# A change to a kernel

A Trainium2 kernel in raw Bass. Each change is traced through the code before it is run; then its result is given, and at the end why.

## The inputs

From the reference program:

~~~python
D_MODEL = 1024
BATCH = 1
SEQ = 512
DEPTH = 2
HEAD_DIM = 64
HEADS_A = 8
VDIM_A = 2 * HEAD_DIM
WIDTH_A = HEADS_A * VDIM_A
DILATED_GROUPS = ((128, 1), (512, 4), (2048, 16))
N_GROUPS_B = 3
HEADS_PER_GROUP_B = 4
HEADS_B = N_GROUPS_B * HEADS_PER_GROUP_B
WIDTH_B = HEADS_PER_GROUP_B * HEAD_DIM
D_FF = 4 * D_MODEL
ROPE_THETA = 500000.0
ROT_FRACTION = 4
Q_BLOCK = 128
EPS = 1e-6
NEG_INF = -1e30
Q_A_COLS = HEADS_A * 2 * HEAD_DIM
K_A_COLS = HEADS_A * 2 * HEAD_DIM
V_A_COLS = HEADS_A * VDIM_A
QKV_B_COLS = HEADS_B * HEAD_DIM
GATE_COLS = 2 * D_MODEL
IN_COLS = Q_A_COLS + K_A_COLS + V_A_COLS + 3 * QKV_B_COLS + GATE_COLS
IN_SPLITS = (
    Q_A_COLS,
    Q_A_COLS + K_A_COLS,
    Q_A_COLS + K_A_COLS + V_A_COLS,
    Q_A_COLS + K_A_COLS + V_A_COLS + QKV_B_COLS,
    Q_A_COLS + K_A_COLS + V_A_COLS + 2 * QKV_B_COLS,
    Q_A_COLS + K_A_COLS + V_A_COLS + 3 * QKV_B_COLS,
)
DEPTH_2 = 1
GRID_W = 64
CTX_LEN = 256
N_MOD = 6
MLA_HEADS = 4
MLA_NOPE = 128
def setup_inputs(seed=0):
    out = dict(first_inputs(seed))
    for name, value in second_inputs(seed + 1).items():
        if name != "x":
            out[name + "_2"] = value
    return out
def setup_inputs(seed=0):
    import zlib
    import numpy as np
    out = dict(_drawn_inputs(seed))
    spreads = {}
    factors = {'norm_mix_g': 8.0,
     'norm_mlp_g': 2.691,
     'qk_gain_a': 8.0,
     'lambda_a': 8.0,
     'subln_g_a': 8.0,
     'qk_gain_b': 8.0,
     'gate_bias': 8.0,
     'ctx_2': 6.885,
     'c_ctx_2': 3.566,
     'b_ada_2': 8.0,
     'g_norm1_2': 32.764,
     'g_cq_2': 47.748,
     'w_uq_2': 4.277,
     'g_ckv_2': 56.733,
     'g_qn_2': 42.21,
     'g_kn_2': 45.189,
     'conv_qk_2': 21.878,
     'b_igate_2': 64.0,
     'b_fgate_2': 4.682,
     'g_mlstm_2': 64.0,
     'g_norm2_2': 64.0}
    for name, (base, spread) in spreads.items():
        noise = np.random.default_rng([zlib.crc32(name.encode()), seed]).standard_normal(out[name].shape)
        drawn = base * np.exp(spread * noise) if base else spread * noise
        out[name] = __import__('jax').numpy.asarray(drawn.astype(out[name].dtype))
    for name, factor in factors.items():
        out[name] = (out[name] * factor).astype(out[name].dtype)
    return out
~~~

## The kernel

This version passes the check below. Parts that the changes do not touch are left out, as marked.

~~~python
from contextlib import ExitStack, contextmanager
import numpy as np
import concourse.bass as bass
from concourse import mybir
F32 = mybir.dt.float32
F32R = mybir.dt.float32r
I32 = mybir.dt.int32
U32 = mybir.dt.uint32
BF16 = mybir.dt.bfloat16
ACT = mybir.ActivationFunctionType
ALU = mybir.AluOpType
X = mybir.AxisListType.X
P = 128
D = 1024
KB = D // P
T = 512
TB = T // P
CTX = 256
# ... lines 19 to 27 left out
BANK = 512
# ... lines 29 to 46 left out
HI, LO = 0, 1
PASSES = ((HI, HI), (HI, LO), (LO, HI))
class Steps:
# ... lines 50 to 58 left out
    def again(self):
        self.eng.sem_clear(self.done)
        self.n = 0
# ... lines 62 to 64 left out
def stage(nc, *names):
    with ExitStack() as ctx:
        sems = [ctx.enter_context(nc.semaphore(n)) for n in names]
        with nc.Block(no_gpsimd_drain=True) as block:
            yield (block, *sems)
        for first, end in runs(s.num for s in sems):
            nc.sync.sem_clear(range(first, end))
# ... lines 72 to 80 left out
def bank(ps, i, n=BANK):
    return ps[:, i * BANK:i * BANK + n]
# ... lines 83 to 92 left out
A_FIRST, B_FIRST = 24, 88
# ... lines 94 to 113 left out
ENTRY_BANK = 3
# ... lines 115 to 183 left out
def mix_stage(nc, M, V, E, d, layer, norm):
# ... lines 185 to 192 left out
    with stage(nc, *names) as (block, *sems):
        raw_here = sems[:RAWS]
        (hi_done, lo_dve, lo_pool, tile_used, unit_done, freed_even, freed_odd, squared, summed,
# ... lines 196 to 199 left out
         next_here1, next_here2, next_here3, next_high, next_low, act_done, dve_done) = sems[RAWS:]
        next_here = (next_here0, next_here1, next_here2, next_here3)
        g_col, scale_col, shift_col = norm
        sums = bank(M.ps, ENTRY_BANK)
# ... lines 204 to 260 left out
        def _(pe):
# ... lines 262 to 352 left out
            for j in range(HALVES):
                first = A_FIRST if j < B_FIRST else B_FIRST
# ... lines 355 to 457 left out
        def _(act):
# ... lines 459 to 464 left out
            def square(m):
                u = OUT_UNIT + m
                act.wait_ge(freed[u % 2], u // 2 + 1)
                if m >= 3:
                    act.wait_ge(sq_added, m - 3 if m > 3 else 1)
                act.activation(squares[m % 3], M.x[:, m], ACT.Square).then_inc(sq_made, 1)
# ... lines 471 to 483 left out
            def unit_first(u):
                kind, part, which, b = unit_kind(u)
# ... lines 486 to 495 left out
                if which == 2:
                    if kind == "B" and b == 0:
                        act.wait_ge(valued, 16 * part + 16)
# ... lines 499 to 515 left out
            def unit_back(u):
                kind, part, which, b = unit_kind(u)
                act.wait_ge(qk_turned, qk_count(u) + 1)
                if kind == "B" and b == 0:
                    act.wait_ge(valued, 16 * part + 16)
# ... lines 521 to 587 left out
            for j in range(HALVES + 1):
                first = A_FIRST if j <= B_FIRST else B_FIRST
# ... lines 590 to 661 left out
        def _(dve):
# ... lines 663 to 678 left out
            def unit_rope(u):
                if not is_qk(u):
                    return
                kind, part, which, b = unit_kind(u)
# ... lines 683 to 713 left out
            def b_peak(n):
# ... lines 715 to 717 left out
                elif n == 0:
# ... lines 719 to 759 left out
            def late_sum(n):
# ... lines 761 to 763 left out
                dve.tensor_tensor_reduce(V.late[:, :], V.late[:, :], V.late_row[:, :], 1.0, 0.0, ALU.mult,
                                         ALU.add, accum_out=M.mod[:, SOON + n, 0:1]).then_inc(late_used, 1)
                if n == late_sums - 1:
                    dve.wait_ge(late_used, late_sums)
                    at, wide = COLS["ada_b"]
                    step(dve.tensor_tensor(M.mod[:, SOON:wide, 0], M.mod[:, SOON:wide, 0], M.cols[:, at + SOON:at + wide],
# ... lines 770 to 774 left out
            entry_rows(dve, step, M, V.norm, sums, shift_col, root, h_scaled, h_plain, h_high, h_ready)
# ... lines 776 to 835 left out
            for m in range(KB):
# ... lines 837 to 844 left out
                elif m == 0:
# ... lines 846 to 849 left out
            for m in range(KB):
                u = OUT_UNIT + m
                dve.wait_ge(unit_done, u + 1)
                dve.scalar_tensor_tensor(M.x[:, m], proj(u), M.mod[:, 2 * KB + m, 0:1], M.x[:, m], ALU.mult,
# ... lines 854 to 856 left out
                elif m < 7:
                    low_next(m - 3)
def add_squares(pool, squares, total, sq_made, sq_added, tiles=range(1, KB - 1)):
    for m in tiles:
        pool.wait_ge(sq_made, m + 1)
        if m > 1:
            pool.wait_ge(sq_added, m - 1)
        pool.tensor_tensor(total, squares[0] if m == 1 else total, squares[m % 3], ALU.add).then_inc(sq_added, 1)
def sum_squares(pe, M, out, squares, total, sq_made, sq_added):
    pe.wait_ge(sq_added, KB - 2)
    pe.matmul(out, M.ones[:, :], total, start=True, stop=False)
    pe.wait_ge(sq_made, KB)
    pe.matmul(out, M.ones[:, :], squares[(KB - 1) % 3], start=False, stop=True)
def entry_places(nc, name, base, offset):
    def at(part, start, *shape):
        return nc.alloc_sbuf_tensor_at(f"{name}_{part}", [P, *shape], F32, offset=base + 1024 * (offset + start))
# ... lines 873 to 876 left out
def entry_root(act, step, M, N, sums, root):
    step(act.activation(N.ln[:, :], sums, ACT.Ln, bias=M.eps[:, 0:1], scale=1.0 / D))
    act.activation(N.rstd[:, :], N.ln[:, :], ACT.Exp, scale=-0.5).then_inc(root, 1)
def entry_high(act, M, N, shift_col, k, scaled, h_high):
    act.wait_ge(scaled, k + 1)
    act.activation(M.H[:, HI, k], N.tmp[:, k % 2], ACT.Identity, bias=shift_col[:, k:k + 1],
                   scale=M.gs[:, k:k + 1]).then_inc(h_high, 1)
def entry_rows(dve, step, M, N, sums, shift_col, root, scaled, plain, h_high, h_ready):
    def scale(k):
# ... lines 886 to 888 left out
        dve.tensor_tensor(N.tmp[:, k % 2], M.x[:, k], N.rstd[:, :], ALU.mult).then_inc(scaled, 1)
    dve.wait_ge(root, 1)
    refine(step, dve, N.rstd[:, :], sums, 1.0 / D, N.work[:, :])
    scale(0)
    for k in range(KB):
        dve.wait_ge(scaled, k + 1)
# ... lines 895 to 912 left out
        for w, (dst, wave) in enumerate(((M.CC, M.cos16), (M.SS, M.sin16))):
            step(dve.scalar_tensor_tensor(dst[:, t], wave[:, :, :], scale,
                                          grow[:, t, w].unsqueeze(1).broadcast_to([P, TB, 16]),
                                          ALU.mult, ALU.mult))
    step(dve.tensor_copy(M.gate_bias[:, :], col("gate_bias")))
    step(dve.tensor_tensor(M.subln[:, :], col("subln"), col("lam_init")[:, 1:2], ALU.mult))
def gated_mlp_stage(nc, M, E, u_tiles, v_tiles, first, groups, side, norm, sums_bank, next_cols=None, ctx=None):
    G = 4
# ... lines 921 to 934 stand in the diff
        @block.sync
        def _(sp):
            def load_u(g, j):
                sp.dma_start(E.raw_u[:, j], u_tiles[first * G + g * G + j]).then_inc(u_here[j], 16)
            def next_u(g, j):
                sp.wait_ge(u_ready, g * G + (j + 1))
                load_u(g + 1, j)
            for j in range(G):
                load_u(1, j)
            sp.dma_start(E.raw_v, v_tiles[first]).then_inc(v_here, 16)
            if ctx is not None:
                sp.dma_start(E.ctx[:, :, :], ctx).then_inc(ctx_here, 16)
            if next_cols is not None:
# ... lines 948 to 951 left out
            sp.wait_ge(v_ready, G)
            sp.dma_start(E.raw_v, v_tiles[first + 1]).then_inc(v_here, 16)
            with sp.Fori(1, GROUPS - 2) as g:
# ... lines 955 to 958 left out
                sp.wait_ge(v_ready, g * G + G)
                sp.dma_start(E.raw_v, v_tiles[first + g + 1]).then_inc(v_here, 16)
            next_u(GROUPS - 2, 2)
            next_u(GROUPS - 2, 3)
            sp.wait_ge(v_ready, (GROUPS - 1) * G)
            sp.dma_start(E.raw_v, v_tiles[first + (GROUPS - 1)]).then_inc(v_here, 16)
        def side_tile(j):
            return side.tiles[:, j]
        def side_source(i):
            return side.w[i]
        slots = side.slots
# ... lines 970 to 972 left out
        def _(pool):
            for c, row in enumerate(side.rows):
                pool.dma_start(side.conds[c], row).then_inc(side.rows_here, 16)
            if ctx is not None:
                pool.wait_ge(ctx_here, 16)
                for k in range(KB):
                    if k:
                        pool.wait_ge(ctx_added, k)
                    to = E.ctx_sq if k else E.ctx_sum
                    pool.tensor_tensor(to[:, :], E.ctx[:, k], E.ctx[:, k], ALU.mult).then_inc(ctx_made, 1)
                    pool.wait_ge(ctx_made, k + 1)
                    if k:
                        pool.tensor_tensor(E.ctx_sum[:, :], E.ctx_sum[:, :], E.ctx_sq[:, :], ALU.add).then_inc(ctx_added, 1)
# ... lines 986 to 1002 stand in the diff
                    to = side.product[:, :]
# ... lines 1004 to 1012 stand in the diff
                for j in range(G):
                    for n, (a, b) in enumerate(PASSES):
                        last = pe.matmul(bank(M.ps, j), E.v[:, a, j, k * P:(k + 1) * P], E.h[:, b, k],
                                         start=k + n == 0, stop=k == KB - 1 and n == 2)
                    if k == KB - 1:
                        last.then_inc(u_done, 1)
        def ups(pe, g):
            for j in range(G):
                pe.wait_ge(u_ready, g * G + (j + 1))
                pe.wait_ge(activated, g * G + (j + 1))
                for k in range(KB):
                    for n, (a, b) in enumerate(PASSES):
                        last = pe.matmul(bank(M.ps, j), E.u[:, a, j % SLOTS, k * P:(k + 1) * P], E.h[:, b, k],
                                         start=k + n == 0, stop=k == KB - 1 and n == 2)
                last.then_inc(u_done, 1)
        def downs(pe, g):
            pe.wait_ge(v_ready, g * G + G)
            pe.wait_ge(coef_ready, g * G + 2 * G)
            for m in range(KB):
                pe.wait_ge(added, g * KB + (m + 1))
                for j in range(G):
                    for n, (a, b) in enumerate(PASSES):
# ... lines 1035 to 1051 stand in the diff
        def _(act):
            step = Steps(act, act_done)
            act.preload_act_table_set(LN_EXP)
            act.sem_inc(activated, G)
            act.sem_inc(u_high, G)
            entry_root(act, step, M, E.norm, sums, root)
            def high_u(g, j):
                act.wait_ge(u_here[j], g * 16)
                act.wait_ge(u_done, g * G + (G - SLOTS + j + 1))
                step(act.copy(E.u[:, HI, j % SLOTS], E.raw_u[:, j]))
                act.sem_inc(u_high, 1)
            def high_coef(g):
                act.wait_ge(v_done, g * KB + KB)
                for j in range(G):
                    act.wait_ge(scaled, g * G + (j + 1))
                    step(act.copy(E.coef[:, HI, j], E.act[:, j]))
                    act.sem_inc(coef_high, 1)
                act.wait_ge(v_here, g * 16 + 16)
# ... lines 1070 to 1076 left out
            def first_activations():
                for j in range(G):
                    act.wait_ge(u_done, G + j + 1)
                    act.wait_ge(coef_ready, j + 1)
                    step(act.activation(E.act[:, j], bank(M.ps, j), ACT.Relu))
                    act.sem_inc(activated, 1)
            def activations(g, more):
                for j in range(G):
                    high_v(j)
                    act.wait_ge(u_done, g * G + (G + j + 1))
                    act.wait_ge(coef_ready, g * G + (j + 1))
                    step(act.activation(E.act[:, j], bank(M.ps, j), ACT.Relu))
                    act.sem_inc(activated, 1)
                    if j + SLOTS < G:
                        high_u(g, j + SLOTS)
                    elif more:
                        high_u(g + 1, j + SLOTS - G)
            for k in range(KB):
                entry_high(act, M, E.norm, shift_col, k, h_scaled, h_high)
                if k in (3, 5):
                    first_high((k - 3) // 2)
            first_activations()
            step.again()
            with act.Fori(0, GROUPS - 2) as g:
                high_coef(g)
                activations(g + 1, True)
# ... lines 1103 to 1113 stand in the diff
                    act.wait_ge(sq_added, m - 3 if m > 3 else 1)
                act.activation(squares[m % 3], M.x[:, m], ACT.Square).then_inc(sq_made, 1)
        @block.vector
        def _(dve):
            step = Steps(dve, dve_done)
            dve.sem_inc(added, 4)
            dve.sem_inc(coef_ready, G)
            dve.sem_inc(u_ready, G)
            step(dve.scalar_tensor_tensor(M.gs[:, :], scale_col, 1.0, g_col, ALU.add, ALU.mult))
            dve.sem_inc(cols_used, 1)
            entry_rows(dve, step, M, E.norm, sums, shift_col, root, h_scaled, h_plain, h_high, h_ready)
            def low_u(g, j):
# ... lines 1126 to 1133 stand in the diff
            def low_v(g, j):
                dve.wait_ge(v_high, g * G + (j + 1))
                step(dve.tensor_tensor(E.v[:, LO, j], E.raw_v[:, j], E.v[:, HI, j], ALU.subtract))
                dve.sem_inc(v_ready, 1)
            def scales(g, more, beside=None):
                for j in range(G):
                    if beside is not None:
                        low_v(beside, j)
                    dve.wait_ge(activated, g * G + (G + j + 1))
                    step(dve.tensor_tensor(E.act[:, j], E.act[:, j], E.act[:, j], ALU.mult))
                    dve.sem_inc(scaled, 1)
                    if j + SLOTS < G:
# ... lines 1146 to 1159 stand in the diff
                dve.wait_ge(activated, G + j + 1)
# ... lines 1161 to 1175 stand in the diff
                dve.wait_ge(cols_here, 16)
# ... lines 1177 to 1189 stand in the diff
    SLOTS = 8
    SUMS = SOON
    ring, rows, opened = at("set_ring", 0, SLOTS, D), at("set_rows", 32, 3, D), at("set_open", 44, 3, D)
    mask, mask16 = at("set_mask", 56, TB * W_B), at("set_mask16", 68, TB * W_B, dt=BF16)
    pos, freq, ang, turns, far = (at("set_pos", 76, TB, dt=I32), at("set_freq", 77, 8), at("set_ang", 78, TB, 8),
                                  at("set_turns", 79, TB, 8), at("set_far", 80, TB))
    with stage(nc, *[f"ada_here{j}" for j in range(SLOTS)], "loaded", "ada_used", "act_done", "dve_done", "reduced",
               "cond_ready", "silu", "halved", "kept", "waves", "x_here", "sq_made", "sq_used") as (block, *s):
        ada_here, (loaded, ada_used, act_done, dve_done, reduced, cond_ready, silu, halved, kept,
                   waves, x_here, sq_made, sq_used) = s[:SLOTS], s[SLOTS:]
# ... lines 1200 to 1220 left out
        def _(pe):
            for k in range(KB):
                pe.wait_ge(sq_made, k + 1)
# ... lines 1224 to 1226 left out
        def _(dve):
            step = Steps(dve, dve_done)
# ... lines 1229 to 1234 left out
            for dst, quarter in ((M.sin16[:, :, 8:16], 0.0), (M.cos16[:, :, 0:8], 0.25)):
# ... lines 1236 to 1239 left out
                for part in TWO_PI[1:]:
                    step(dve.scalar_tensor_tensor(dst, turns[:, :, :], -part, dst, ALU.mult, ALU.add))
# ... lines 1242 to 1263 left out
        def _(act):
            step = Steps(act, act_done)
# ... lines 1266 to 1276 left out
            for k in range(KB):
                if k >= 2:
                    act.wait_ge(sq_used, k - 1)
                act.activation(sq[:, k % 2], M.x[:, k], ACT.Square).then_inc(sq_made, 1)
def mlp_places(nc, base):
    def at(name, offset, *shape, dt=F32):
        return nc.alloc_sbuf_tensor_at(name, [P, *shape], dt, offset=base + 1024 * offset)
    E = Named()
    E.slots = 2
    E.u, E.v, E.coef = (at("mlp_u", 32, 2, E.slots, D, dt=F32R), at("mlp_v", 100, 2, 4, D, dt=F32R),
                        at("mlp_coef", 64, 2, 4, T, dt=F32R))
    E.raw_u, E.raw_v, E.act = at("mlp_raw_u", 80, 4, D), at("mlp_raw_v", 48, 4, D), at("mlp_act", 148, 4, T)
    E.tiles, E.product, E.rows = at("mlp_tiles", 132, 4, D), at("mlp_product", 96, D), at("mlp_rows", 174, 2, D)
    E.raw_u, E.raw_v, E.act, E.tiles = E.raw_u[:, :, :], E.raw_v[:, :, :], E.act[:, :, :], E.tiles[:, :, :]
    E.sums = at("mlp_sums", 182, 2, KB)
    E.ctx, E.ctx_sq, E.ctx_sum = at("mlp_ctx", 160, KB, CTX), at("mlp_ctx_sq", 168, CTX), at("mlp_ctx_sum", 169, CTX)
    E.norm = entry_places(nc, "mlp_norm", base, 64)
    return E
def block_one(nc, M, d, base):
# ... lines 1296 to 1298 left out
    def mod(i):
        return M.mod[:, i * KB:(i + 1) * KB, 0]
    V, E = mix_places(nc, base), mlp_places(nc, base)
    E.h = M.H
    M.ctx = E.ctx
    for layer in range(DEPTH):
        M.mod = M.mods[layer]
        mix_stage(nc, M, V, E, d, layer, (col("g_mix"), mod(1), mod(0)))
        side = Named()
        if layer == 0:
            side.w, side.first, side.rows = d["w_ada"], 48, [M.cond_rows[0]]
        else:
            side.w, side.first, side.rows = d["w_ada2"], 0, [M.cond_rows[1], M.cond_rows[2]]
        side.slots = 4
        side.conds = [E.rows[:, c] for c in range(len(side.rows))]
        side.tiles, side.product, side.sums, side.out = E.tiles, E.product, E.sums, M.mods[layer + 1]
        side.here, side.rows_here = M.side_here[layer][0:4], M.side_here[layer][4]
        norm = col("g_mlp"), mod(4), mod(3)
        if layer == 0:
            gated_mlp_stage(nc, M, E, d["w_up"], d["w_down"], 0, FB // 4, side, norm, ENTRY_BANK, d["cols"][1])
        else:
            gated_mlp_stage(nc, M, E, d["w_up"], d["w_down"], FB // 4, FB // 4, side, norm, 1, ctx=d["ctx"])
def two_places(nc, base):
# ... lines 1322 to 1350 left out
    N.part = at("part", 60, TB, P)
# ... lines 1352 to 1369 left out
def columns_stage(nc, M, N, d):
# ... lines 1371 to 1375 left out
    def mod(i, c):
        return M.mod[:, i * KB:(i + 1) * KB, c]
# ... lines 1378 to 1381 left out
    def two(first, rows=P):
        return M.ps[0:rows, first * BANK:(first + 2) * BANK].rearrange("p (h n) -> p h n", h=2)[:, :, 0:HALF]
    def halves(x):
        return x.rearrange("p (h n) -> p h n", h=2)
    with stage(nc, "raw_here0", "raw_here1", "raw_here2", "krg_here", "first_here", "second_here", "sel_here",
               "grow_here", "late_here", "root", "scaled", "high", "h_ready", "hi_done", "lo_pool",
               "lo_dve", "tile_used", "unit_done", "copied", "gated", "rows_in", "biased", "logs", "squared", "summed",
               "rooted", "refined", "latent_done", "nat_ready", "spread", "bordered", "convolved", "opened", "conv_done",
               "v_done", "v_copied", "o_done", "o_open", "act_done", "dve_done") as (
            block, raw_here0, raw_here1, raw_here2, krg_here, first_here, second_here, sel_here,
            grow_here, late_here, root, scaled, high, h_ready, hi_done, lo_pool,
            lo_dve, tile_used, unit_done, copied, gated, rows_in, biased, logs, squared, summed,
            rooted, refined, latent_done, nat_ready, spread, bordered, convolved, opened, conv_done,
# ... lines 1395 to 1402 left out
        sums = M.ps[:, CTX:2 * BANK]
# ... lines 1404 to 1448 left out
        def _(pe):
# ... lines 1450 to 1506 left out
            for i in range(4):
                j = 7 + i
                pe.wait_ge(*lo_count(j))
                for kk in range(2):
                    k = 2 * i + kk
                    for b in range(AB):
                        last = split_sum(bank(M.ps, V_BANKS[b]), 3, lambda x: N.H[:, x, k, b * P:(b + 1) * P],
                                         lambda y: N.w[:, y, j % 3, kk * T:(kk + 1) * T], k == 0, k == KB - 1)
                        if k == KB - 1:
                            last.then_inc(v_done, 1)
# ... lines 1517 to 1535 left out
            last.then_inc(spread, 1)
# ... lines 1537 to 1559 left out
        def _(act):
# ... lines 1561 to 1574 left out
            for k in range(KB):
                act.wait_ge(scaled, k + 1)
# ... lines 1577 to 1632 left out
            for b in range(AB):
                act.wait_ge(v_done, b + 1)
# ... lines 1635 to 1642 left out
        def _(dve):
# ... lines 1644 to 1652 left out
            for k in range(KB):
# ... lines 1654 to 1657 left out
                dve.sem_inc(scaled, 1)
# ... lines 1659 to 1730 left out
            dve.wait_ge(spread, 1)
# ... lines 1732 to 1753 left out
def attend_stage(nc, M, N, d):
# ... lines 1755 to 1759 left out
    def two(first, rows=P):
# ... lines 1761 to 1769 left out
    slots = {}
# ... lines 1771 to 1784 left out
    with stage(nc, "raw_here0", "raw_here1", "raw_here2", "v_done", "v_copied", "q_done", "k_done", "q_sq", "k_sq",
# ... lines 1786 to 1825 left out
        def _(pe):
# ... lines 1827 to 1888 left out
            for b in range(AB):
                o = b if b < 4 else b + 2
                pe.matmul(bank(M.ps, o), N.ckv[:, b * P:(b + 1) * P], N.w_mla[:, 2048:2560], start=True,
                          stop=True).then_inc(v_done, 1)
# ... lines 1893 to 1948 left out
            for n in range(HEAD_STEPS):
# ... lines 1950 to 1953 left out
                pe.wait_ge(scaled, n + 1)
# ... lines 1955 to 1968 left out
            pe.wait_ge(taken, slots["o", 2] + 1)
# ... lines 1970 to 1982 left out
            pe.wait_ge(taken, slots["o", 3] + 1)
            project(0, [KB - 1])
            project(1, [KB - 1])
            for m in range(2, KB):
                pe.wait_ge(w_low, m + 1)
                if m >= 4:
                    pe.wait_ge(added, m - 3)
# ... lines 1990 to 1992 left out
        def _(act):
# ... lines 1994 to 2011 left out
            def out_high(h):
                o = slot_bank("o", h)
                act.wait_ge(filled, slots["o", h] + 1)
# ... lines 2015 to 2030 left out
            for b in range(AB):
                act.wait_ge(v_done, b + 1)
# ... lines 2033 to 2067 left out
            def square(m):
                act.wait_ge(added, m + 1)
                if m >= 3:
                    act.wait_ge(sq_added, m - 3 if m > 3 else 1)
                act.activation(squares[m % 3], M.x[:, m], ACT.Square).then_inc(sq_made, 1)
# ... lines 2073 to 2098 left out
        def _(dve):
# ... lines 2100 to 2106 left out
            def open_combo(c):
                way, h = combo(c)
                o = slot_bank("a", c)
                dve.wait_ge(filled, slots["a", c] + 1)
# ... lines 2111 to 2114 left out
            def weighs(c, b):
# ... lines 2116 to 2120 left out
                dve.wait_ge(filled, slots["s", c, b] + 1)
# ... lines 2122 to 2126 left out
            def close_combo(c):
# ... lines 2128 to 2132 left out
                sums = nd[:, :, :, P]
# ... lines 2134 to 2207 left out
            for n in range(HEAD_STEPS):
# ... lines 2209 to 2212 left out
                dve.sem_inc(scaled, 1)
# ... lines 2214 to 2224 left out
            for m in range(KB):
# ... lines 2226 to 2229 left out
                dve.sem_inc(added, 1)
# ... lines 2231 to 2246 left out
    Q.first, Q.z = at("first", 110, TB, H), at("z", 110.25, TB, H)
# ... lines 2248 to 2261 left out
    Q.coef, Q.weight = at("coef", 150, 2, 4, DENSE, dt=F32R), at("weight", 162, 2, DENSE * 2 // P, 4, P // 2)
# ... lines 2263 to 2271 left out
def route_stage(nc, M, Q, d, early_dram, norm):
    H2, RING, BEHIND = 2 * PEER_HEADS, 3, 4
    with stage(nc, *[f"raw_here{n}" for n in range(RING)], *[f"keys_here{n}" for n in range(4)], "small_here", "hi_done",
               "lo_done", "q_done", "q_copied", "scored", "s_copied", "topped", "levelled", "exped", "picked", "turned",
               "natural_done", "ident_ready", *[f"u_here{n}" for n in range(4)], "u_high", "u_low", "u_done", "opened",
               "root", "h_scaled", "h_plain", "h_high", "h_ready", "act_done", "dve_done") as (block, *sems):
        raw_here, keys_here = sems[:RING], sems[RING:RING + 4]
        (small_here, hi_done, lo_done, q_done, q_copied, scored, s_copied, topped, levelled, exped, picked, turned,
         natural_done, ident_ready, u_here0, u_here1, u_here2, u_here3, u_high, u_low, u_done, opened, root, h_scaled,
         h_plain, h_high, h_ready, act_done, dve_done) = sems[RING + 4:]
        u_here = (u_here0, u_here1, u_here2, u_here3)
        g_col, scale_col, shift_col = norm
        sums = bank(M.ps, 6)
# ... lines 2285 to 2327 left out
        def _(pe):
            def ups(e):
                pe.wait_ge(u_low, e + 1)
                if e >= 2:
                    pe.wait_ge(opened, e - 1)
                for k in range(KB):
                    for n, (x, y) in enumerate(PASSES):
                        last = pe.matmul(bank(M.ps, 6 + e % 2, DENSE), Q.early_u[:, x, e % 3, k * P:(k + 1) * P],
                                         Q.h[:, y, k, 0:DENSE], start=k + n == 0, stop=k == KB - 1 and n == 2)
                last.then_inc(u_done, 1)
# ... lines 2338 to 2448 left out
        def _(dve):
            step = Steps(dve, dve_done)
            def top_four(rows, top, at):
                dve.wait_ge(dve_done, step.n)
                for b in range(TB):
                    step.mark(dve.max(top[:, b, 0:8], rows[:, b]))
                for b in range(TB):
                    dve.wait_ge(dve_done, step.n - TB + 1)
                    step.mark(dve.max_index(at[:, b, 0:8], top[:, b, 0:8], rows[:, b]))
                for b in range(TB):
                    dve.wait_ge(dve_done, step.n - TB + 1)
                    step.mark(dve.match_replace(rows[:, b], top[:, b, 0:8], rows[:, b], -3.0e38))
                for b in range(TB):
                    dve.wait_ge(dve_done, step.n - TB + 1)
                    step.mark(dve.max(top[:, b, 8:16], rows[:, b]))
                for b in range(TB):
                    dve.wait_ge(dve_done, step.n - TB + 1)
                    step.mark(dve.max_index(at[:, b, 8:16], top[:, b, 8:16], rows[:, b]))
                dve.wait_ge(dve_done, step.n)
# ... lines 2468 to 2527 left out
def spread_stage(nc, M, Q, d, spread_dram, early_dram):
    G, HALF_T, LATER = 8, P // 2, 4
    TURNS, BLOCKS = DENSE // G, DENSE // P
    EACH = TURNS // EARLY_SPREAD
    tiles = EARLY[EARLY_ROUTE:] + PLAIN[:AHEAD]
    with stage(nc, *[f"raw_here{n}" for n in range(4)], "hots", "hots_used", "laid", "turned_over", "away", "hots_act", "u_high", "u_low", "u_done",
# ... lines 2534 to 2561 left out
        def _(pe):
            for g in range(TURNS):
# ... lines 2564 to 2572 left out
                e, part = divmod(g, EACH)
# ... lines 2574 to 2584 left out
        def _(act):
# ... lines 2586 to 2611 left out
            for q in range(2 * TURNS):
                block_of, at = divmod(q * 4, P)
                side, at = divmod(at, HALF_T)
                if at == 0 and block_of:
                    act.wait_ge(M.kept[side], 16 * block_of)
# ... lines 2617 to 2621 left out
                e, part = divmod(q, 2 * EACH)
# ... lines 2623 to 2652 left out
def experts_stage(nc, M, Q, d, spread_dram, early_dram, rows_here, out):
    G = 4
    with stage(nc, *[f"u_here{n}" for n in range(4)], *[f"v_here{n}" for n in range(4)], "w_here_even", "w_here_odd",
# ... lines 2656 to 2658 left out
               "dve_done") as (block, *sems):
        u_here, v_here, w_here, act_here = sems[:4], sems[4:8], sems[8:10], sems[10:12]
        (u_high, u_ready, v_high, v_ready, u_done, v_done, activated, scaled, coef_high,
         coef_ready, rows_used, own_open, own_ready, taken, turned, added, written, act_done, dve_done) = sems[12:]
# ... lines 2663 to 2666 left out
        def _(sp):
# ... lines 2668 to 2671 left out
            def load_v(t):
                if t >= 4:
                    sp.wait_ge(v_ready, t - 3)
                sp.dma_start(Q.raw_v[:, t % 4], d["v_tiles"][t // 4][:, t % 4]).then_inc(v_here[t % 4], 16)
            def load_weights(g):
                if g >= 2:
                    sp.wait_ge(scaled, (g - 1) * G)
                sp.dma_start(Q.weight[:, g % 2], spread_dram[:, :, g * G:(g + 1) * G].rearrange("s i j t -> i s j t")).then_inc(
                    w_here[g % 2], 16)
            def load_act(t):
                e = EARLY.index(t)
                if t >= 4:
                    sp.wait_ge(coef_ready, t - 3)
# ... lines 2685 to 2687 left out
            for side in range(2):
                sp.wait_ge(M.kept[side], 16 * (DENSE // P))
# ... lines 2690 to 2702 left out
            for m in range(KB):
                sp.wait_ge(added, m + 1)
# ... lines 2705 to 2707 left out
        def _(pool):
            for n in range(2 * P):
                if n >= 4:
                    pool.wait_ge(rows_used, n - 3)
                pool.indirect_dma_start(Q.rows[:, n % 4], None, d["u_rows" if n < P else "v_rows"],
                                        bass.IndirectOffsetOnAxis(ap=Q.expert[:, n % P:n % P + 1], axis=0)).then_inc(
                    rows_here[n % 4], 16)
        @block.tensor
        def _(pe):
            def ups(t):
                i = PLAIN.index(t)
                if i >= AHEAD:
                    pe.wait_ge(u_ready, i - AHEAD + 1)
                if i >= 2:
                    pe.wait_ge(activated, i - 1)
                for k in range(KB):
                    for n, (x, y) in enumerate(PASSES):
                        last = pe.matmul(bank(M.ps, 6 + i % 2, DENSE), Q.u[:, x, i % 4, k * P:(k + 1) * P],
                                         Q.h[:, y, k, 0:DENSE], start=k + n == 0, stop=k == KB - 1 and n == 2)
                last.then_inc(u_done, 1)
            def downs(t):
                pe.wait_ge(v_ready, t + 1)
                pe.wait_ge(coef_ready, t + 1)
                for b in range(3):
                    for n, (x, y) in enumerate(PASSES):
                        for half in range(2):
                            last = pe.matmul(bank(M.ps, 2 * b + half), Q.coef[:, x, t % 4, b * P:(b + 1) * P],
                                             Q.v[:, y, t % 4, half * BANK:(half + 1) * BANK], start=t + n == 0,
                                             stop=t == NT - 1 and n == 2)
                last.then_inc(v_done, 1)
# ... lines 2738 to 2744 left out
            pe.wait_ge(activated, len(PLAIN))
            pe.wait_ge(rows_used, 2 * P)
            for m in range(KB):
                for b in range(3):
                    if m % 4 == 0:
                        pe.wait_ge(taken, 3 * (m // 4) + b + 1)
                    if b == 0 and m >= 2:
                        pe.wait_ge(added, m - 1)
# ... lines 2753 to 2757 left out
        def _(act):
# ... lines 2759 to 2765 left out
            def high_v(t):
                act.wait_ge(v_here[t % 4], 16 * (t // 4 + 1))
                if t >= 4:
                    act.wait_ge(v_done, t - 3)
                act.copy(Q.v[:, HI, t % 4], Q.raw_v[:, t % 4]).then_inc(v_high, 1)
            def activate(t):
# ... lines 2772 to 2775 left out
                if t >= 4:
                    act.wait_ge(coef_ready, t - 3)
                act.activation(Q.act[:, t % 4], bank(M.ps, 6 + i % 2, DENSE), ACT.Gelu).then_inc(activated, 1)
            def high_coef(t):
                act.wait_ge(scaled, t + 1)
                if t >= 4:
                    act.wait_ge(v_done, t - 3)
                act.copy(Q.coef[:, HI, t % 4], Q.act[:, t % 4]).then_inc(coef_high, 1)
# ... lines 2784 to 2800 left out
            act.wait_ge(v_done, NT)
# ... lines 2802 to 2805 left out
        def _(dve):
# ... lines 2807 to 2814 left out
            def low_v(t):
                dve.wait_ge(v_high, t + 1)
                dve.tensor_tensor(Q.v[:, LO, t % 4], Q.raw_v[:, t % 4], Q.v[:, HI, t % 4],
                                  ALU.subtract).then_inc(v_ready, 1)
            def scale(t):
                g = t // G
                dve.wait_ge(w_here[g % 2], 16 * (g // 2 + 1))
                if plain(t):
                    dve.wait_ge(activated, PLAIN.index(t) + 1)
# ... lines 2824 to 2826 left out
                dve.tensor_tensor(opened, opened, Q.weight[:, g % 2, :, t % G], ALU.mult).then_inc(scaled, 1)
            def low_coef(t):
                dve.wait_ge(coef_high, t + 1)
                dve.tensor_tensor(Q.coef[:, LO, t % 4], Q.act[:, t % 4], Q.coef[:, HI, t % 4],
                                  ALU.subtract).then_inc(coef_ready, 1)
# ... lines 2832 to 2867 left out
            for m in range(KB):
                dve.wait_ge(turned, m + 1)
                dve.scalar_tensor_tensor(M.x[:, m], bank(M.ps, 6 + m % 2), M.mod[:, 5 * KB + m, 0:1], M.x[:, m], ALU.mult,
                                         ALU.add).then_inc(added, 1)
def block_two(nc, M, d, base, out):
    def mod(i, c=0):
        return M.mod[:, i * KB:(i + 1) * KB, c]
    M.mod = M.mods[2]
# ... lines 2876 to 2880 left out
    M.H = Q.h
# ... lines 2882 to 2890 left out
        M = Named()
        M.ps = ctx.enter_context(nc.psum_tensor("ps", [P, 8 * BANK], F32))
        M.side_here = [[ctx.enter_context(nc.semaphore(f"side_here{layer}_{j}")) for j in range(5)]
                       for layer in range(2)]
        M.kept = [ctx.enter_context(nc.semaphore(f"kept_{n}")) for n in ("even", "odd")]
        M.early_kept = [ctx.enter_context(nc.semaphore(f"early_kept{n}")) for n in range(KEPT)]
        M.late_here = [ctx.enter_context(nc.semaphore(f"late_here{j}")) for j in range(2)]
        M.rows_here = [ctx.enter_context(nc.semaphore(f"rows_here{j}")) for j in range(4)]
        M.x = sb("x", KB, T)
        M.ident, M.ones, M.eps = sb("ident", P), sb("ones", P), sb("eps", 1)
        M.gs, M.g2, M.lam = sb("gs", KB), sb("g2", KB), sb("lam", 2)
        M.cols = sb("cols", NCOLS)
        M.mods = [sb("mod_first", 48, 1), sb("mod_second", 48, 1), sb("mod_third", 48, 2)]
        M.gcol, M.subln, M.nlam, M.gate_bias = sb("gcol", 4), sb("subln_s", 1), sb("nlam", 1), sb("gate_bias_s", 16)
        M.cos16, M.sin16 = sb("cos16", TB, 16), sb("sin16", TB, 16)
        M.CC, M.SS = sb("rope_cos", 4, TB, 16), sb("rope_sin", 4, TB, 16)
        d["mask"] = nc.dram_tensor("mask16", (P, TB, W_B), BF16, kind="Internal").ap()
        M.cond_rows = nc.dram_tensor("cond_rows", (3, P, D), F32, kind="Internal").ap()
# ... lines 2909 to 3059 left out
~~~

## The check

Each version is built for the chip and then run in the instruction-level simulator with its race detector on. The run must end, and the outputs must be finite and agree with the reference within bounds. A version can fail by a data race, a semaphore race, a deadlock, NaN or inf, wrong values, a read of memory that it has not written, or a refusal by the build. The simulator fills memory that was never written with NaN and refuses most reads of bytes that still belong to an earlier tile.

## Change 1, to the kernel above

~~~diff
--- before.py
+++ after.py
@@ -921,14 +921,15 @@
     GROUPS = groups
     SLOTS = E.slots
     BOTH = 2
+    SPREAD = 2 * BOTH if len(side.conds) > 1 else 0
     with stage(nc, *[f"u_here{j}" for j in range(G)],
                "v_here", "u_high", "u_ready", "v_high", "v_ready", "u_done", "activated",
-               "scaled", "coef_high", "coef_ready", "v_done", "added", "act_done", "dve_done",
+               "scaled", "coef_high", "coef_ready", "v_done", "part_done", "added", "act_done", "dve_done",
                "side_used", "sq_made", "sq_added", "ctx_here", "ctx_made", "ctx_added", "root", "h_scaled", "h_plain",
                "h_high", "h_ready", "cols_used", "cols_here") as (block, *s):
         u_here = s[:G]
         (v_here, u_high, u_ready, v_high, v_ready, u_done, activated, scaled,
-         coef_high, coef_ready, v_done, added, act_done, dve_done, side_used, sq_made, sq_added, ctx_here, ctx_made, ctx_added,
+         coef_high, coef_ready, v_done, part_done, added, act_done, dve_done, side_used, sq_made, sq_added, ctx_here, ctx_made, ctx_added,
          root, h_scaled, h_plain, h_high, h_ready, cols_used, cols_here) = s[G:]
         g_col, scale_col, shift_col = norm
         sums = bank(M.ps, 6)
@@ -986,17 +987,25 @@
                     else:
                         pool.sem_inc(ctx_added, 1)
             pool.sem_inc(side_used, slots)
-            with pool.Fori(0, 48 // slots) as g:
-                for j in range(slots):
-                    pool.wait_ge(side_used, g * slots + (j + 1))
-                    pool.dma_start(side_tile(j), side_source(side.first + g * slots + j)).then_inc(side.here[j], 16)
+            if SPREAD:
+                with pool.Fori(0, SPREAD) as g:
+                    for m in range(KB):
+                        pool.wait_ge(side_used, g * KB + (m + 1))
+                        pool.dma_start(side_tile(m % slots), side_source(side.first + g * (KB // 2) + (
+                            m // 2 + m % 2 * KB * BOTH))).then_inc(side.here[m % slots], 16)
+            with pool.Fori(SPREAD, 6) as g:
+                for m in range(KB):
+                    pool.wait_ge(side_used, g * KB + (m + 1))
+                    pool.dma_start(side_tile(m % slots), side_source(side.first + g * KB + m)).then_inc(
+                        side.here[m % slots], 16)
             add_squares(pool, squares, total, sq_made, sq_added)
-        def side_sums(dve, step, g, m, conds):
+        def side_sums(dve, step, g, m, spread):
             slots = side.slots
             j = m % slots
             dve.wait_ge(side.rows_here, 16 * len(side.rows))
             dve.wait_ge(side.here[j], g * (KB // slots * 16) + 16 * (m // slots + 1))
             tile = side_tile(j)
+            conds = side.conds[:2 if spread and m % 2 == 0 else 1]
             for c, cond in enumerate(conds):
                 to = tile
                 if c + 1 < len(conds):
@@ -1004,9 +1013,12 @@
                 step(dve.tensor_tensor_reduce(to, tile, cond, 1.0, 0.0, ALU.mult, ALU.add,
                                               accum_out=side.sums[:, c, m:m + 1]))
             dve.sem_inc(side_used, 1)
-            if m == KB - 1:
-                for c in range(len(conds)):
-                    step(dve.tensor_copy(side.out[:, bass.ds(g * KB, KB), c], side.sums[:, c, :]))
+            if m == KB - 1 and not spread:
+                step(dve.tensor_copy(side.out[:, bass.ds(g * KB, KB), 0], side.sums[:, 0, :]))
+            elif m == KB - 1:
+                for c in range(2):
+                    step(dve.tensor_copy(side.out[:, bass.ds(g * (KB // 2), KB // 2), c], side.sums[:, c, 0:KB:2]))
+                step(dve.tensor_copy(side.out[:, bass.ds(g * (KB // 2) + BOTH * KB, KB // 2), 0], side.sums[:, 0, 1:KB:2]))
         def first_ups(pe):
             for k in range(KB):
                 pe.wait_ge(h_ready, k + 1)
@@ -1035,17 +1047,46 @@
                         last = pe.matmul(bank(M.ps, 4 + m % 4), E.v[:, a, j, m * P:(m + 1) * P],
                                          E.coef[:, b, j], start=j + n == 0, stop=j == G - 1 and n == 2)
                 last.then_inc(v_done, 1)
+        def last_downs(pe):
+            def part(j, m, n, start=False, stop=False):
+                a, b = PASSES[n]
+                return pe.matmul(bank(M.ps, (4 + m) % 8), E.v[:, a, j, m * P:(m + 1) * P], E.coef[:, b, j],
+                                 start=start, stop=stop)
+            pe.wait_ge(v_ready, (GROUPS - 2) * G + G)
+            pe.wait_ge(coef_ready, (GROUPS - 2) * G + 2 * G)
+            pe.wait_ge(activated, (GROUPS - 1) * G + 2 * G)
+            for j in range(G):
+                for m in range(KB):
+                    if j == 0:
+                        pe.wait_ge(added, (GROUPS - 2) * KB + min(m + 1, 4))
+                    for n in range(3):
+                        last = part(j, m, n, start=j + n == 0)
+                last.then_inc(part_done, 1)
+            pe.wait_ge(v_ready, (GROUPS - 1) * G + 1)
+            pe.wait_ge(coef_ready, (GROUPS - 1) * G + G + 1)
+            for m in range(KB):
+                for n in range(3):
+                    part(0, m, n)
+            pe.wait_ge(v_ready, (GROUPS - 1) * G + G)
+            pe.wait_ge(coef_ready, (GROUPS - 1) * G + 2 * G)
+            for m in range(KB):
+                for j in range(1, G):
+                    for n in range(3):
+                        last = part(j, m, n, stop=j == G - 1 and n == 2)
+                last.then_inc(v_done, 1)
         @block.tensor
         def _(pe):
             pe.sem_inc(u_done, G)
             pe.sem_inc(v_done, KB)
             first_ups(pe)
-            with pe.Fori(0, GROUPS - 1) as g:
+            with pe.Fori(0, GROUPS - 2) as g:
                 ups(pe, g + 1)
                 downs(pe, g)
-            downs(pe, GROUPS - 1)
+            ups(pe, GROUPS - 1)
+            last_downs(pe)
             if ctx is not None:
                 pe.wait_ge(ctx_added, KB)
+                pe.wait_ge(added, 4 + (GROUPS - 2) * KB + 5)
                 pe.matmul(M.ps[:, CTX:2 * CTX], M.ones[:, :], E.ctx_sum[:, :], start=True, stop=True)
             sum_squares(pe, M, bank(M.ps, sums_bank), squares, total, sq_made, sq_added)
         @block.scalar
@@ -1103,11 +1144,15 @@
                 step.again()
             high_coef(GROUPS - 2)
             activations(GROUPS - 1, False)
-            high_coef(GROUPS - 1)
+            act.wait_ge(v_here, (GROUPS - 1) * 16 + 16)
             for j in range(G):
+                act.wait_ge(part_done, j + 1)
+                act.wait_ge(scaled, (GROUPS - 1) * G + (j + 1))
+                step(act.copy(E.coef[:, HI, j], E.act[:, j]))
+                act.sem_inc(coef_high, 1)
                 high_v(j)
             for m in range(KB):
-                act.wait_ge(added, 4 + (GROUPS - 1) * KB + m + 1)
+                act.wait_ge(added, 4 + (GROUPS - 2) * KB + m + 1)
                 if m == 0:
                     act.wait_ge(coef_ready, GROUPS * G + G)
                 if m >= 3:
@@ -1126,8 +1171,8 @@
                 dve.wait_ge(u_high, g * G + (j + 1))
                 step(dve.tensor_tensor(E.u[:, LO, j % SLOTS], E.raw_u[:, j], E.u[:, HI, j % SLOTS], ALU.subtract))
                 dve.sem_inc(u_ready, 1)
-            def low_coef(g):
-                for j in range(G):
+            def low_coef(g, first=0, end=G):
+                for j in range(first, end):
                     dve.wait_ge(coef_high, g * G + (j + 1))
                     step(dve.tensor_tensor(E.coef[:, LO, j], E.act[:, j], E.coef[:, HI, j], ALU.subtract))
                     dve.sem_inc(coef_ready, 1)
@@ -1146,14 +1191,14 @@
                         low_u(g, j + SLOTS)
                     elif more:
                         low_u(g + 1, j + SLOTS - G)
-            def adds(g, conds=()):
+            def adds(g, spread=None, bank_of=lambda m: 4 + m % 4):
                 for m in range(KB):
                     dve.wait_ge(v_done, g * KB + (KB + m + 1))
-                    step(dve.scalar_tensor_tensor(M.x[:, m], bank(M.ps, 4 + m % 4), M.mod[:, 5 * KB + m, 0:1], M.x[:, m],
+                    step(dve.scalar_tensor_tensor(M.x[:, m], bank(M.ps, bank_of(m)), M.mod[:, 5 * KB + m, 0:1], M.x[:, m],
                                                   ALU.mult, ALU.add))
                     dve.sem_inc(added, 1)
-                    if conds:
-                        side_sums(dve, step, g, m, conds)
+                    if spread is not None:
+                        side_sums(dve, step, g, m, spread)
             for j in range(SLOTS):
                 low_u(1, j)
             for j in range(G):
@@ -1161,15 +1206,16 @@
                 step(dve.tensor_tensor(E.act[:, j], E.act[:, j], E.act[:, j], ALU.mult))
                 dve.sem_inc(scaled, 1)
             step.again()
-            with dve.Fori(0, BOTH) as g:
+            if SPREAD:
+                with dve.Fori(0, SPREAD) as g:
+                    low_coef(g)
+                    scales(g + 1, True, g)
+                    adds(g, True)
+                    step.again()
+            with dve.Fori(SPREAD, GROUPS - 2) as g:
                 low_coef(g)
                 scales(g + 1, True, g)
-                adds(g, side.conds)
-                step.again()
-            with dve.Fori(BOTH, GROUPS - 2) as g:
-                low_coef(g)
-                scales(g + 1, True, g)
-                adds(g, side.conds[:1])
+                adds(g, False)
                 step.again()
             if next_cols is not None:
                 at, wide = COLS["ada_b"]
@@ -1177,13 +1223,12 @@
                 step(dve.tensor_tensor(side.out[:, :, 0], side.out[:, :, 0], M.cols[:, at:at + wide], ALU.add))
             low_coef(GROUPS - 2)
             scales(GROUPS - 1, False, GROUPS - 2)
-            adds(GROUPS - 2)
+            for j in range(G):
+                low_coef(GROUPS - 1, j, j + 1)
+                low_v(GROUPS - 1, j)
             if next_cols is not None:
                 layer_params(dve, step, M, lambda name: M.cols[:, COLS[name][0]:sum(COLS[name])], 1)
-            low_coef(GROUPS - 1)
-            for j in range(G):
-                low_v(GROUPS - 1, j)
-            adds(GROUPS - 1)
+            adds(GROUPS - 2, bank_of=lambda m: (4 + m) % 8)
 def setup_stage(nc, M, d, base):
     def at(name, offset, *shape, dt=F32):
         return nc.alloc_sbuf_tensor_at(name, [P, *shape], dt, offset=base + 1024 * offset)
~~~

### Trace

1. The diff in order.
   - Stage header: `SPREAD` (4 with two conds, else 0) and a new semaphore `part_done`.
   - Pool: 48 side loads become `Fori(0, SPREAD)` plus `Fori(SPREAD, 6)`, eight loads a trip, on `side_used` and `side.here`.
   - `side_sums`: conds chosen by parity of m; strided copies from `side.sums` to `side.out`.
   - PE: `last_downs` sums the last two groups into banks `(4 + m) % 8`; the loop is one trip shorter; the ctx matmul gains a wait on `added`.
   - ACT: last coef copies wait `part_done`; squares wait `added` one group lower.
   - DVE: `low_coef` takes a range; `adds` takes `spread` and `bank_of`; the final order changes and one `adds` is gone.

2. Group count. Side work needs 48 tiles in six trips of 8, and the DVE loops end at `GROUPS - 2`. `D_FF` is 4096, which is 32 tiles of 128 in groups of `G = 4`, so `GROUPS` is 8 and `GROUPS - 2` is 6. The pool's constant 6 agrees.

3. Side tiles, layer 1. With g=0, even m loads tiles 0..3 and odd m loads 16..19; with g=3, 12..15 and 28..31. Then g=4 and 5 load 32..47. The copies put even sums at `out[g*4..g*4+3]` for both conds and odd sums at `16 + g*4` for cond 0. Every column 0..47 of cond 0 and 0..15 of cond 1 is written once. Layer 0 has `SPREAD` 0 and stores all eight sums at `g*KB`. Both sides of the strided copies are [128, 4] F32 in SBUF, legal for VectorE.

4. Side semaphores. Pool starts `side_used` at 4; load number L waits L+1, so load 4 follows the use of tile 0. At g=5, m=7 the wait is 48, and 4 + 44 uses suffice. `side.here[j]` gains 32 a trip; the DVE wait at g=3, m=6 is 96+32 = 128, met by the eighth load of slot 2. A slot holds only one load in flight, since its reload waits for the use. Closed.

5. Does phase one of `last_downs` start over live banks? `pe.wait_ge(activated, (GROUPS - 1) * G + 2 * G)` is 36 = 4 + 32, so all ACT reads of banks 0..3 are over. Bank 4+m was last read by the group 5 add of m+4, which brings `added` to 4+40+m+5 = 49+m; the wait is 48+m+1. For m=0 that is 49, for m=3 it is 52. Each bank has `start` once, at j+n == 0, and later matmuls accumulate; the eight open sums lie in eight different banks, so no `first_mm` clears another's bits, as the Trainium skill's PSUM page requires.

6. Can the coef and v copies overwrite operands in use? ACT waits `part_done` j+1, then writes `E.coef[:, HI, j]`, then `high_v(j)`. `part_done` is on the last matmul of j over all eight m, and the TensorE page says that matmuls complete in program order. DVE writes LO only after `coef_high` or `v_high`. Closed for HI and LO. The body of `high_v` is left out; its `v_here` wait is now explicit at 7*16+16 = 128, equal to eight loads.

7. Does the handshake cycle? DVE finishes `scales(7)` and then waits `coef_high` 29; ACT gives it after `part_done` 1 and `scaled` 29. PE's first phase needs `v_ready` 28, `coef_ready` 32 and `added` up to 52, all produced before. Then `v_ready` 29 and `coef_ready` 33 follow from j=0, and 32 and 36 from j=3. `v_done` goes from 8+48 = 56 to 64, and the final `adds(6)` waits 57..64. No cycle. `layer_params` only moves later on the same engine; its targets are not operands of the final adds as far as printed.

8. Squares. `added` ends at 4+56 = 60, and ACT waits 53+m, from 53 to 60. The read of `M.x[:, m]` therefore follows its add. At m=0 the wait `coef_ready` 36 releases `E.act`. The places of `squares` and `total` are left out, so nothing rests on them.

9. The banks now read by the final adds: m=0..3 in 4..7, and m=4..7 in 0, 1, 2, 3. What is written to those banks next? In layer 1 the ctx matmul writes `M.ps[:, CTX:2 * CTX]`, columns 256..511, bank 0. Its wait is 4+48+5 = 57, exactly the add of m=4. Closed.

10. `sum_squares` writes `bank(M.ps, sums_bank)`. Layer 1 passes 1, the bank of m=5. Its first wait is `sq_added` 6: the pool's m=6 add needs `sq_made` 7, hence square 6, hence `added` 59, which follows the add of m=5. Ordered.

11. Layer 0 passes `ENTRY_BANK`, which is 3, the bank of m=7 since (4+7) % 8 = 3. The first matmul, `pe.matmul(out, M.ones[:, :], total, start=True, stop=False)`, stands behind only `pe.wait_ge(sq_added, KB - 2)`. By step 10 that reaches back to `added` 59, the add of m=6. The add of m=7 raises `added` to 60; only `square(7)` waits for it, giving `sq_made` 8, and PE waits `sq_made` 8 only after that first matmul. In layer 0 `ctx is None`, so the new wait on `added` does not exist either.

12. Does another edge order them? DVE issues the m=7 add after raising `added` to 59, so 59 says nothing about it. PE's earlier waits (`coef_ready` 36, `v_ready` 32) precede all final adds. `v_done` 64 orders PE before DVE, the opposite direction. Nothing makes the write of bank 3 wait for the read of bank 3. In the old code the last adds read banks 4..7 and bank 3 had been emptied by activations, so the short wait was enough. By the PSUM page a TensorE write beside a VectorE read of one bank and quadrant is a collision, and `start=True` would overwrite the sum.

13. Weighing. Counts, side columns and handshakes close, and the ctx bank is guarded. The unguarded place is bank 3 in layer 0: DVE's m=7 read against PE's first sum matmul. In time the ACT and pool steps probably let the read finish first, so values might survive, but no semaphore orders the pair on any schedule. A race detector should report it, as a data race on PSUM.

Verdict before the run: it fails with a data race (chance of passing: 8 in 100).

### Result

The version failed with a data race.

~~~text
PsumBankConflict: PSUM bank conflict (core 0): PE WRITE(ps) and the earlier DVE READ(ps) both use PSUM bank 3, partitions 0-31, and nothing orders them: the earlier instruction is DVE instruction #1233 and engine PE is only synchronized with DVE instructions through #1232.
Prior Instruction I-8716 : DVE TensorScalarPtr wait:S[v_done]>=64 out=[dt.float32@x_set+3584:[[4096, 128], [1, 512]]] in=[dt.float32@ps_set+1536:[[4096, 128], [1, 512]], dt.float32@mod_first_set+47:[[48, 128], [1, 1]], dt.float32@x_set+3584:[[4096, 128], [1, 512]]] op0=AluOpType.mult reverse0=False op1=AluOpType.add reverse1=False apply_transpose=False is_tensor_scalar_addr=False is_scalar_tensor_tensor=True is_tensor_tensor_scan=False negate_second_output=False  update:S[dve_done]++1
Current Instruction I-7933 :  PE Matmult wait:S[sq_added]>=6 out=[dt.float32@ps_set+1536:[[4096, 128], [1, 512]]] in=[dt.float32@mlp_act_387_set+1536:[[2048, 128], [1, 512]], dt.float32@ones_set:[[128, 128], [1, 128]]] start_tensor_calc=True stop_tensor_calc=False tile_size=(128, 128) tile_position=(0, 0) 
~~~

## Trying a fix

Step 11 found this fault: in layer 0 the PE write of `ps_set+1536` (bank 3) behind `S[sq_added]>=6` is unordered with DVE instruction #1233, the m=7 add behind `S[v_done]>=64`. The first sum matmul has to wait for `added` 60.

~~~diff
--- before.py
+++ after.py
@@ -1089,4 +1089,5 @@
                 pe.wait_ge(added, 4 + (GROUPS - 2) * KB + 5)
                 pe.matmul(M.ps[:, CTX:2 * CTX], M.ones[:, :], E.ctx_sum[:, :], start=True, stop=True)
+            pe.wait_ge(added, 4 + (GROUPS - 1) * KB)
             sum_squares(pe, M, bank(M.ps, sums_bank), squares, total, sq_made, sq_added)
         @block.scalar
~~~

The new wait is 4 + 7*8 = 60, which only the m=7 add reaches, so the read of bank 3 ends before the sum matmul. That add needs `v_done` 64, already issued by PE, so no cycle arises. Layer 1 meets the same wait harmlessly. The remaining risk is a second fault hidden behind this stop, in layer 1's split side tiles or in left-out lines; the trace closed the printed counts, so a pass is likely. Chance of passing: 88 in 100.

The patched version passed the check.

The pass confirms in the simulator that PE's wait for `added` 60 orders the bank 3 read before the sum matmul; the patched version was not run on a chip. This cures the fault and keeps the whole change. It gives up the overlap of the first sum matmul with the m = 7 add, in layer 1 too, where bank 1 was already ordered by the m = 5 add. No other printed place needs mending.

## Why change 1 failed

The rule is that of the Trainium skill's PSUM page: a TensorE write and a VectorE read at once in one bank and quadrant collide. Before the change the last adds read banks 4 to 7, and the activations had already emptied bank 3. A chip is exposed too: the last `v_done` increment releases the DVE read just before PE reaches the sum matmul, which starts if `sq_added` is already 6. That overlap is not run.

The trace in hindsight. The forecast of a data race was right. Steps 11 and 12 decided it and hold.

The message's wait on `v_done` for 64 confirms the eight groups of step 2, which rested on the left-out `FB`. Step 8 left the place of `total` open; the message puts it in `mlp_act`. Step 13's "probably let the read finish first" is a guess that nothing printed supports. Step 7's "only moves later" is false: `layer_params` now stands after `low_coef(GROUPS - 1)` and `low_v(GROUPS - 1, j)`, but before `adds(GROUPS - 2)`, which used to precede it. The fault does not turn on this. The pass of the patched version settles, for the simulator, the side columns and handshakes, which it keeps.

To carry over. When a change spreads results over more PSUM banks, list for every call, layer by layer, which bank and quadrants the next matmul writes, with `start=True` or without, and check that its wait reaches the last read there by another engine.
